# A change to a kernel

A Trainium2 kernel in raw Bass. Each change is traced through the code before it is run; then its result is given, and at the end why.

## The inputs

From the reference program:

~~~python
D_MODEL = 1024
BATCH = 1
SEQ = 256
DEPTH = 1
GRID_W = 64
CTX_LEN = 256
HEAD_DIM = 64
ATTN_HEADS = 8
ATTN_KV_HEADS = 2
GQA_GROUP = ATTN_HEADS // ATTN_KV_HEADS
RET_HEADS = 8
ATTN_WIDTH = ATTN_HEADS * HEAD_DIM
KV_WIDTH = ATTN_KV_HEADS * HEAD_DIM
RET_WIDTH = RET_HEADS * HEAD_DIM
MIX_WIDTH = ATTN_WIDTH + RET_WIDTH
IN_PROJ_WIDTH = ATTN_WIDTH + 2 * KV_WIDTH + 4 * RET_WIDTH
SPLITS = (ATTN_WIDTH, ATTN_WIDTH + KV_WIDTH, ATTN_WIDTH + 2 * KV_WIDTH,
          ATTN_WIDTH + 2 * KV_WIDTH + RET_WIDTH, ATTN_WIDTH + 2 * KV_WIDTH + 2 * RET_WIDTH,
          ATTN_WIDTH + 2 * KV_WIDTH + 3 * RET_WIDTH)
FFN_HIDDEN = -(-8 * D_MODEL // (3 * 256)) * 256
N_MOD = 6
QBLOCK = 128
RET_CHUNK = 128
ROPE_BASE = 10000.0
ATTN_SCALE = HEAD_DIM ** -0.5
EPS = 1e-6
D_MIX = D_MODEL
HGRN_W = D_MIX // 2
CONV_W = D_MIX - HGRN_W
HGRN_HEADS = 4
HGRN_DV = HGRN_W // HGRN_HEADS
HGRN_DK = 128
HGRN_F = HGRN_HEADS * HGRN_DK
CONV_GROUPS = 8
CONV_K = 3
CHUNK = 64
def setup_inputs(seed=0):
    out = dict(first_inputs(seed))
    for name, value in second_inputs(seed + 1).items():
        if name != "x":
            out[name + "_2"] = value
    return out
def setup_inputs(seed=0):
    import zlib
    import numpy as np
    out = dict(_drawn_inputs(seed))
    spreads = {}
    factors = {'g_post_mix': 2.733,
     'g_post_ffn': 2.841,
     'q_norm_g': 8.0,
     'k_norm_g': 8.0,
     'ffn1_norm_2': 5.902,
     'mix_norm_2': 2.919,
     'lb_param_2': 8.0,
     'hgrn_out_norm_2': 8.0,
     'xattn_norm_2': 8.0,
     'mem_norm_2': 8.0,
     'ffn2_norm_2': 24.046,
     'final_norm_2': 8.085}
    for name, (base, spread) in spreads.items():
        noise = np.random.default_rng([zlib.crc32(name.encode()), seed]).standard_normal(out[name].shape)
        drawn = base * np.exp(spread * noise) if base else spread * noise
        out[name] = __import__('jax').numpy.asarray(drawn.astype(out[name].dtype))
    for name, factor in factors.items():
        out[name] = (out[name] * factor).astype(out[name].dtype)
    return out
~~~

## The kernel

This version passes the check below. Parts that the changes do not touch are left out, as marked.

~~~python
from contextlib import ExitStack
import math
import numpy as np
import concourse.bass as bass
from concourse import mybir
F32 = mybir.dt.float32
F32R = mybir.dt.float32r
I32 = mybir.dt.int32
ALU = mybir.AluOpType
ACT = mybir.ActivationFunctionType
AX = mybir.AxisListType
P = 128
T = 256
TB = T // P
D = 1024
KC = D // P
HD = 64
HEADS = 8
KV_HEADS = 2
GROUP = HEADS // KV_HEADS
PAIRS = HEADS // 2
# ... lines 22 to 98 left out
def shape_constants():
    i = np.arange(P, dtype=np.float32)
    ident = np.eye(P, dtype=np.float32)
# ... lines 102 to 128 left out
class BankPlan:
# ... lines 130 to 133 left out
    def streamed(self, name, bank):
        self.of[name] = (bank, self.fills[bank], None)
        self.fills[bank] += 1
    def signalled(self, name, bank):
        self.of[name] = (bank, self.fills[bank], self.signals[bank])
        self.fills[bank] += 1
        self.signals[bank] += 1
FIRST_T = [(stage, q) for stage in ("xT", "ctxT") for q in range(4)]
def plan_banks():
    plan = BankPlan()
# ... lines 144 to 152 left out
        for tb in range(TB):
            for half in range(2):
                plan.streamed(("down", f, tb, half), tb * 2 + half)
    def four_transposes(stage, banks=(4, 5, 6, 7)):
# ... lines 157 to 159 left out
        for tb in range(TB):
# ... lines 161 to 173 left out
        plan.streamed(("vr", tile), b)
# ... lines 175 to 178 left out
    for tb in range(TB):
# ... lines 180 to 183 left out
    for tb in range(TB):
        plan.streamed(("qr", tb), 1 + tb)
    plan.signalled(("kaT", 0), 0)
    plan.signalled(("modT", 2), 7)
    for q in range(2):
        plan.signalled(("qaT", q), 3 + q)
    for tb in range(TB):
        plan.streamed(("gr", tb), [5, 2][tb])
    for q in range(2):
        plan.signalled(("qrT", q), [4, 7][q])
    for p in range(ATT_PAIRS):
        for kv in range(KV_HEADS):
            plan.signalled(("scores", p, kv), [[0, 1], [6, 3]][p % 2][kv])
# ... lines 197 to 206 stand in the diff
    for q in range(4):
        plan.signalled(("gain_row", q), 6 + q % 2)
    for q in range(2):
        plan.signalled(("mixT", q), 2 * q)
    values(0, [6, 7])
    four_transposes("ffn0T", (4, 5, 2, 3))
    ffn(0)
# ... lines 214 to 217 left out
    for part, banks in [("zf", [0, 1]), ("zq", [2, 3]), ("zi", [0, 1]), ("zc", [2, 3]), ("zu", [0, 1]),
                        ("zb", [2, 3]), ("uT", [0, 1]), ("zg", [0, 1])]:
# ... lines 220 to 223 left out
        for tb, bank in enumerate(banks):
# ... lines 225 to 245 left out
        for tb in range(TB):
# ... lines 247 to 249 left out
        for tb in range(TB):
# ... lines 251 to 255 left out
    for half in range(2):
        for tb in range(TB):
# ... lines 258 to 260 left out
        for tb in range(TB):
# ... lines 262 to 265 left out
def two_blocks_kernel(nc, io):
    plan = plan_banks()
# ... lines 268 to 270 left out
    def sem(name):
        if name not in named:
            named[name] = sems.enter_context(nc.semaphore(name))
        return named[name]
    with sems, stack:
        def sb(name, shape, dt=F32):
            return stack.enter_context(nc.sbuf_tensor(name, shape, dt))
# ... lines 278 to 283 left out
        xn = sb("xn", [P, TB, D])
# ... lines 285 to 310 left out
        ident = fixed[:, 0:P]
# ... lines 312 to 327 left out
        arena = sb("arena", [P, ARENA])
        def carve(start, *shape):
            n = int(np.prod(shape))
            assert start + n <= ARENA, (start, n)
            v = arena[:, start:start + n]
            if len(shape) == 2:
                return v.rearrange("p (a b) -> p a b", b=shape[1])
            if len(shape) == 3:
                return v.rearrange("p (a b c) -> p a b c", b=shape[1], c=shape[2])
            return v
        at = 4096
        qaT, kaT = carve(0, PAIRS, T), carve(1024, KV_HEADS, 4 * P)
        qrT = carve(2048, PAIRS, T)
        krT = xn[:].rearrange("p b d -> p (b d)").rearrange("p (h t) -> p h t", t=T)
        mem_in = memV
        const1 = carve(at, N_CONST1); at += N_CONST1
        vr = carve(at, 4, 512); ctx_in = carve(at, TB, D); at += 2048
        kava = carve(at, 4, 256); at += 1024
        staged = carve(at, 4, 512)
        decay_arg, decay_mat = carve(at, P), carve(at + 384, 384)
        decay_mats = [decay_mat]
        q_decs, q_decayeds = [carve(at + 768, 2, T)], [carve(at + 1280, 2, T)]; at += 2048
        krn_qrn = carve(at, UNIT)
        krn = carve(at, TB, 512); y_mix = carve(at, TB, D); at += 1024
        qrn = carve(at, TB, 512); at += 1024
        qan = carve(at, TB, 512); at += 1024
        k_fb = carve(at, 2, TB, 512)
        ret_p, probs = carve(at, 2, 2 * T), carve(at + 1024, 2, 512); at += 2048
        prob_bufs = [probs, krn]
        gain_diag = [qrn.rearrange("p a n -> p (a n)"), qan.rearrange("p a n -> p (a n)")]
# ... lines 358 to 363 stand in the diff
        ka_all = carve(at, 4, P); at += 512
# ... lines 365 to 370 stand in the diff
        head_rms = sb("head_rms", [P, 16])
        head_rstd = sb("head_rstd", [P, 16])
        row_max = sb("row_max", [P, 16])
        row_sum = sb("row_sum", [P, 16])
        row_inv = sb("row_inv", [P, 16])
        def c1(name, a=0, b=None):
            lo, hi = CONST1[name]
            return const1[:, lo + a:(lo + b if b is not None else hi)]
        gate = carve(2 * 2 * UP * T, 3, TB, 256)
        y_ffn = carve(2 * 2 * UP * T + 3 * TB * 256, TB, D)
# ... lines 381 to 402 left out
        bank = [stack.enter_context(nc.psum_tensor(f"bank{b}", [P, 512], F32)) for b in range(8)]
# ... lines 404 to 413 left out
        def free(eng, name):
            b, k, _ = plan.of[name]
            if k:
                eng.wait_ge(bank_read[b], k)
            return bank[b]
        def filled(eng, name):
            b, _, s = plan.of[name]
            eng.wait_ge(bank_full[b], s + 1)
            return bank[b]
        def read_out(eng, name):
            b, k, _ = plan.of[name]
            eng.wait_ge(bank_read[b], k + 1)
        def bank_of(name):
            return bank[plan.of[name][0]]
        def full_sem(name):
            return bank_full[plan.of[name][0]]
        def read_sem(name):
            return bank_read[plan.of[name][0]]
# ... lines 432 to 437 left out
        def heads_bc(ap, n, d):
            return ap.unsqueeze(2).to_broadcast([P, n, d])
        def over_heads(ap, n, d):
            return ap.unsqueeze(1).to_broadcast([P, n, d])
# ... lines 442 to 455 left out
        def _(sp):
# ... lines 457 to 507 left out
            sp.dma_start(io["out"][0], xn[:, 0, :]).then_inc(sem("stored"), 16)
            sp.wait_ge(sem("first_half_out"), 1)
            sp.dma_start(io["out"][1][:, 0:512], xn[:, 1, 0:512]).then_inc(sem("stored"), 16)
            sp.wait_ge(sem("out_ready"), 3)
            sp.dma_start(io["out"][1][:, 512:1024], xn[:, 1, 512:1024]).then_inc(sem("stored"), 16)
            sp.wait_ge(sem("stored"), 16 * 3)
        @block.scalar
        def _(act):
            def high_part(v_slot, u_slot, loads, used, waits=True):
# ... lines 517 to 519 left out
                act.activation(w_hi[:, v_slot, :], raw[:, u_slot, :], ACT.Copy).then_inc(hi_ready, 1)
# ... lines 521 to 535 left out
            def norm_stats(src, ready):
# ... lines 537 to 541 left out
                act.activation(squares_out[0], src[:, 0, :], ACT.Square, accum_out=ssq[:, 0:1]).then_inc(sem("norm_ss_a"), 1)
# ... lines 543 to 547 left out
            def context_norm():
# ... lines 549 to 552 left out
                for tb, junk, done in ((0, squares_out[0], "norm_ss_a"), (1, ropes_ab, "norm_ss_v")):
                    act.activation(junk, ctx_in[:, tb, :], ACT.Square, accum_out=ssq[:, tb:tb + 1]).then_inc(sem(done), 1)
# ... lines 555 to 558 left out
                for tb, done in ((0, "xn_a"), (1, "xn_v")):
                    act.activation(ctx_in[:, tb, :], ctx_in[:, tb, :], ACT.Copy, scale=rstd[:, tb:tb + 1]).then_inc(sem(done), 1)
            def norm_scale(src, dst):
                act.activation(dst[:, 0, :], src[:, 0, :], ACT.Copy, scale=rstd[:, 0:1]).then_inc(sem("xn_a"), 1)
# ... lines 563 to 579 left out
            def copy_out(name, dst, func=ACT.Copy, n=512, scale=1.0):
                act.activation(dst, bank_of(name)[:, 0:n], func, scale=scale).then_inc(read_sem(name), 1)
# ... lines 582 to 626 left out
            def queries_out(name, dst, qs=(0, 1)):
                for q in qs:
                    b = filled(act, (name, q))
                    act.activation(dst[:, 2 * q:2 * q + 2, :].rearrange("p a t -> p (a t)"), b[:, :], ACT.Copy)\
                        .then_inc(read_sem((name, q)), 1)
# ... lines 632 to 638 left out
                copy_out(("vr", tile), vr[:, tile, :])
# ... lines 640 to 649 left out
            for q in range(2):
# ... lines 651 to 655 left out
                ins.then_inc(read_sem(("krT", q)), 1)
# ... lines 657 to 669 left out
            ins.then_inc(read_sem(("kaT", 0)), 1)
# ... lines 671 to 677 left out
            def attention_probs(p):
                act.wait_ge(sem("neg_max"), p + 1)
                for kv in range(KV_HEADS):
                    s = 2 * p + kv
                    if p >= 2:
                        filled(act, ("probsT", p - 2, kv))
                    act.activation(prob_bufs[p % 2][:, kv, :], bank_of(("scores", p, kv))[:, :], ACT.Exp, scale=HD ** -0.5,
                                   bias=row_max[:, s:s + 1], accum_out=row_sum[:, s:s + 1]).then_inc(read_sem(("scores", p, kv)), 1)
            def decays(r):
                act.wait_ge(sem("decay_arg"), r + 1)
                if r >= 2:
                    read_out(act, ("ret_scores", r - 2))
                m = decay_mats[r % 2]
                act.activation(m[:, 0:P], c1("bwd_dist", 0, P), ACT.Exp, scale=lg_rows[:, 8 + r:9 + r])
                act.activation(m[:, 2 * P:3 * P], c1("fwd_dist", 2 * P, 3 * P), ACT.Exp, scale=lg_rows[:, r:r + 1])
# ... lines 693 to 703 stand in the diff
                    copy_out(("memV", c, tb), memV[:, tb, c * 512:(c + 1) * 512])
            for p in range(2):
                attention_probs(p)
            split_to(W_OUT + 2)
            queries_out("qrT", qrT)
            act.wait_ge(sem("rope_done"), 8)
            used(W_IN + 10)
            for tb in range(TB):
                copy_out(("gr", tb), silu_gr[:, tb, :])
            for p in range(ATT_PAIRS):
                for kv in range(KV_HEADS):
# ... lines 715 to 717 left out
                    act.activation(probsT_bufs[p % 2][:, kv, :], b[:, :], ACT.Copy).then_inc(read_sem(("probsT", p, kv)), 1)
# ... lines 719 to 723 left out
            filled(act, ("probsT", ATT_PAIRS - 1, 1))
            decays(1)
            act.wait_ge(sem("att_step"), ATT_PAIRS)
            for tb in range(TB):
                act.activation(hT_hi[:, 0:4, tb * P:(tb + 1) * P], bank_of(("att", tb))[:, :].rearrange("p (a t) -> p a t", t=P),
                               ACT.Copy).then_inc(sem("T_hi"), 1)
            for r in range(2, HEADS):
                if r % 2 == 0:
                    query_decays(r)
# ... lines 733 to 744 stand in the diff
            split_T("mixT", n=2, first=4)
            for q in range(4):
                b = filled(act, ("gain_row", q))
                act.activation(gain_row(q // 2, q % 2), b[:, :], ACT.Copy)\
                    .then_inc(read_sem(("gain_row", q)), 1)
            split_to(W_V[0] + 2)
# ... lines 751 to 769 left out
            def ffn(f):
                up, dn = W_UP[f], W_DN[f]
                def silu_gate(c, before):
                    act.wait_ge(split_used, before)
# ... lines 774 to 778 left out
                def gate_hi(c, full, at):
                    act.wait_ge(bank_full[6], full)
                    act.activation(gT_hi[:, at, :] if isinstance(at, slice) else gT_hi[:, bass.ds(at, 2), :],
                                   bank[6][:, :].rearrange("p (a t) -> p a t", t=T), ACT.Copy).then_inc(sem("gateT_hi"), 1)
# ... lines 783 to 849 left out
            def level_decays(p, blk):
                for hp in range(2):
# ... lines 852 to 855 left out
                    act.activation(dec_sets[p % 2][:, :, at:at + 256].rearrange("p l (h t) -> p h l t", t=P),
                                   b[:, :].rearrange("p (h l t) -> p h l t", l=2, t=P), ACT.Exp)\
                        .then_inc(read_sem(("decay", p, blk, hp)), 1)
# ... lines 859 to 866 left out
            for q in range(2):
                b = filled(act, ("hqT", q))
                act.activation(hqT[:, q * 512:(q + 1) * 512], b[:, :], ACT.Copy, scale=P ** -0.5)\
                    .then_inc(read_sem(("hqT", q)), 1)
            for q in range(2):
                b = filled(act, ("hkT", q))
                act.activation(hkT[:, q * 512:(q + 1) * 512], b[:, :], ACT.Copy).then_inc(read_sem(("hkT", q)), 1)
# ... lines 874 to 877 left out
            for step in range(8):
# ... lines 879 to 886 left out
                if step == LEVELS - 2:
                    for j in range(2):
                        b = filled(act, f"uT{j}")
                        act.activation(uT.rearrange("p (c t) -> p c t", t=T + 2)[:, 2 * j:2 * j + 2, 2:T + 2],
                                       b[:, :].rearrange("p (c t) -> p c t", t=T), ACT.Copy).then_inc(read_sem(f"uT{j}"), 1)
# ... lines 892 to 899 left out
            act.activation(crossT, b[:, :], ACT.Copy).then_inc(read_sem("cross"), 1)
            streamed_out(6, "zg", silu_zg, ACT.Silu)
            for blk in range(TB):
                b = filled(act, ("hgrn", blk))
                act.activation(hgrn_sq[blk], b[:, :], ACT.Square).then_inc(sem("hgrn_sq"), 1)
# ... lines 905 to 916 left out
            def mem_queries_T(c):
                for q in (2 * c, 2 * c + 1):
                    b = filled(act, ("mqT", q))
                    act.activation(mqT[:, 2 * q:2 * q + 2, :].rearrange("p a t -> p (a t)"), b[:, :], ACT.Copy)\
                        .then_inc(read_sem(("mqT", q)), 1)
            def mem_probs(h):
# ... lines 923 to 929 left out
                ins.then_inc(read_sem(("mscores", h)), 1)
            def mem_probs_T(h):
# ... lines 932 to 934 left out
                act.activation(mprobsT[:, h % 2, :], b[:, :], ACT.Copy).then_inc(read_sem(("mprobsT", h)), 1)
# ... lines 936 to 965 left out
            act.activation(xn[:, 1, 0:512], xn[:, 1, 0:512], ACT.Copy, scale=row_rstd[:, 1:2]).then_inc(sem("first_half_out"), 1)
        @block.vector
        def _(dve):
            chained = [0]
            def chain(ins):
                chained[0] += 1
                ins.then_inc(sem("dve_chain"), 1)
                dve.wait_ge(sem("dve_chain"), chained[0])
# ... lines 974 to 990 left out
            def norm_stats(src, ready, low=0):
# ... lines 992 to 994 left out
                dve.tensor_tensor_reduce(out=squares_out[0], in0=src[:, 1, :], in1=src[:, 1, :], scale=1.0, scalar=0.0,
                                         op0=ALU.mult, op1=ALU.add, accum_out=ssq[:, 1:2]).then_inc(sem("norm_ss_v"), 1)
# ... lines 997 to 1005 left out
            def shifted_T_parts(parts):
# ... lines 1007 to 1021 left out
                def low(n, name, shift, hi, lo):
                    dve.wait_ge(sem("full_T"), n + 1)
                    k = slice(2 * name[1], 2 * name[1] + 2)
                    dve.tensor_tensor(lo[:, k, :], shift_buf(n), hi[:, k, :].bitcast(F32), ALU.subtract)\
                        .then_inc(read_sem(name), 1)
# ... lines 1027 to 1032 left out
            def split_T(stage, gain=None, shift=None, hi=hT_hi, lo=hT_lo, n=4, first=0, qs=None):
# ... lines 1034 to 1036 left out
                for q in qs or range(n):
# ... lines 1038 to 1041 left out
                    if gain is None:
                        k = slice(first + 2 * q, first + 2 * q + 2)
                        dve.tensor_tensor(lo[:, k, :], b[:, :].rearrange("p (a t) -> p a t", t=T),
                                          hi[:, k, :].bitcast(F32), ALU.subtract).then_inc(read_sem(name), 1)
                    else:
# ... lines 1047 to 1051 left out
                        ins.then_inc(read_sem(name), 1)
            ropes = [0]
            def rope(src, cos, sin, dst, n, scratch=(rope_a, rope_b)):
# ... lines 1055 to 1063 left out
                dve.tensor_tensor(dst, a, b, ALU.add).then_inc(sem("rope_done"), 1)
                ropes[0] += 1
                dve.wait_ge(sem("rope_done"), ropes[0])
            heads = lambda ap: ap.rearrange("p (h d) -> p h d", d=HD)
# ... lines 1068 to 1074 left out
            def mod_columns(g):
                b = filled(dve, ("modT", g))
                dve.tensor_tensor(mod[:, 16 * g:16 * g + 16, :].rearrange("p (j b) c -> p j b c", b=4),
                                  b[:, :].rearrange("p (b j r) -> p j b r", b=4, j=4)[:, :, :, 0:2],
                                  col("b_mod", 16 * g, 16 * g + 16).rearrange("p (j b) -> p j b", b=4).unsqueeze(3)
                                  .to_broadcast([P, 4, 4, 2]), ALU.add).then_inc(read_sem(("modT", g)), 1)
# ... lines 1081 to 1092 left out
            dve.tensor_tensor(a_mix[:], a_mix[:], heads_bc(col("g_pre_mix"), 8, 2), ALU.mult).then_inc(sem("mix_cols"), 1)
# ... lines 1094 to 1111 left out
            for n, base in ((0, 0), (1, HD)):
# ... lines 1113 to 1118 left out
                chain(dve.tensor_tensor(sn[:, :, half:HD], sin_t[:, :, half:HD], over_heads(g[:, 0:half], TB, half), ALU.mult))
            dve.wait_ge(sem("ctx_decay"), 4)
            chain(dve.tensor_scalar(ctx_decay[:], ctx_decay[:], HD ** -0.5, None, ALU.mult))
            read_out(dve, ("ctxT", 3))
            filled(dve, ("ctxT", 3))
            for e in range(2):
                other = slice(64 * (1 - e), 64 * (1 - e) + 64)
                dve.memset(state.rearrange("p a (n e) c -> p a n e c", e=2)[other, :, :, e, :], 0.0)
                dve.memset(krT.rearrange("p (n e) t -> p n e t", e=2)[other, :, e, :], 0.0)
            low_to(W_IN + 4)
            read_out(dve, ("kr", 1))
# ... lines 1130 to 1135 stand in the diff
                    ins = dve.tensor_tensor(heads(k_fb[:, fb, jb, :]), heads(staged[:, 2 + jb, :]),
                                            heads_bc(ctx_decay[:, 2 * fb + jb, :], HEADS, HD), ALU.mult)
# ... lines 1138 to 1143 stand in the diff
            chain(dve.tensor_tensor(sq, kava[:, :, 0:P], kava[:, :, 0:P], ALU.mult))
            dve.reduce_sum(head_ss[:, 0:8], rope_a.rearrange("p (h d) -> p h d", d=HD), AX.X).then_inc(sem("ka_ss"), 1)
            low_to(W_IN + 8)
            dve.wait_ge(sem("ka_rms"), 1)
            chain(dve.reciprocal(head_rstd[:, 0:8], head_rms[:, 0:8]))
            for tile in range(4):
                ins = dve.tensor_tensor(heads(kava[:, tile, 0:P]), heads(kava[:, tile, 0:P]),
                                        heads_bc(head_rstd[:, 2 * tile:2 * tile + 2], 2, HD), ALU.mult)
            chain(ins)
            for tile in range(2):
                dve.tensor_tensor(heads(ka_all[:, tile, :]), heads(kava[:, 2 + tile, 0:P]),
# ... lines 1155 to 1168 left out
            ins.then_inc(read_sem("states"), 1)
# ... lines 1170 to 1188 left out
            def decay_of(r):
# ... lines 1190 to 1193 left out
                dve.scalar_tensor_tensor(out=decay_arg, in0=c1("bwd_dist", P, 2 * P), scalar=lg_rows[:, 8 + r:9 + r], in1=decay_arg,
                                         op0=ALU.mult, op1=ALU.add).then_inc(sem("decay_arg"), 1)
# ... lines 1196 to 1209 left out
            def gain_diagonal(g):
                dve.tensor_tensor(gain_diag[g].rearrange("p (k t) -> p k t", t=P), over_heads(ident, KC, P),
                                  heads_bc(gain_col[:, g, :], KC, P), ALU.mult).then_inc(sem(f"gain_diag{g}"), 1)
# ... lines 1213 to 1231 left out
            for p in range(ATT_PAIRS):
                if p >= 2:
                    normalise(p)
                if p + 2 < ATT_PAIRS:
                    negative_max(p + 2)
                if p in LOW_PAIRS:
                    low_half(W_OUT + 1, LOW_PAIRS.index(p))
                if p == 4:
                    gain_diagonal(0)
# ... lines 1241 to 1264 stand in the diff
                if r + 2 < HEADS:
                    decay_of(r + 2)
                if r in LOW_HEADS:
                    low_half(W_OUT + 2, LOW_HEADS.index(r))
                if r == 1:
                    for tb in range(TB):
                        hi_seen[0] += 1
                        dve.wait_ge(sem("T_hi"), hi_seen[0])
# ... lines 1273 to 1286 stand in the diff
            ins.then_inc(sem("ret_var"), 1)
            dve.wait_ge(sem("ret_rms"), 1)
# ... lines 1289 to 1295 stand in the diff
            low_to(W_V[0] + 2)
            def post_norm(y, name, g):
                n = norms[0]
                norms[0] += 1
                read_out(dve, ("gain_row", 2 * g + 1))
                for c in range(2):
                    product_done(dve, name, c)
                    d = slice(c * 512, (c + 1) * 512)
# ... lines 1304 to 1319 left out
                for tb, c in order:
                    xs = x[:, tb, c * 512:(c + 1) * 512]
                    dve.scalar_tensor_tensor(out=xs, in0=y[:, tb, c * 512:(c + 1) * 512], scalar=rstd[:, tb:tb + 1],
                                             in1=xs, op0=ALU.mult, op1=ALU.add).then_inc(read_sem((*name, tb, c)), 1)
# ... lines 1324 to 1328 left out
            def add_to_x(name, scale=None, low=None):
                for c in range(2):
# ... lines 1331 to 1333 left out
                    for tb in range(TB):
                        key = (*name, tb, c)
                        xs = x[:, tb, c * 512:(c + 1) * 512]
                        dve.scalar_tensor_tensor(out=xs, in0=bank_of(key)[:, :], scalar=1.0 if scale is None else scale,
                                                 in1=xs, op0=ALU.mult, op1=ALU.add).then_inc(read_sem(key), 1)
            def ffn(f):
# ... lines 1340 to 1372 left out
                if f == 1:
                    dve.wait_ge(sem("lb_loaded"), 16)
                    chain(dve.tensor_tensor(lb, lb_p[:, 0, :], lb_p[:, 1, :], ALU.max))
                    dve.tensor_tensor(lb_p[:], lb_p[:], over_heads(lb, 2, 512), ALU.subtract).then_inc(sem("lb_diff"), 1)
# ... lines 1377 to 1406 left out
            dve.tensor_scalar(hk[:], fgate[:], -1.0, 1.0, ALU.mult, ALU.add).then_inc(sem("fgate"), 1)
# ... lines 1408 to 1412 left out
            def keep_pairs(level, name):
                for blk in range(TB):
                    b = filled(dve, (*name, blk))
                    dve.copy_predicated(sc(blk), mask(level + 1), b[:, :].rearrange("p (h t) -> p h t", t=P))\
                        .then_inc(read_sem((*name, blk)), 1)
# ... lines 1418 to 1447 left out
            def gated_convolution():
                for j in range(2):
                    b = filled(dve, f"bT{j}")
                    dve.tensor_tensor(conv[:, 2 * j:2 * j + 2, :], conv[:, 2 * j:2 * j + 2, :],
                                      b[:, :].rearrange("p (c t) -> p c t", t=T), ALU.mult).then_inc(read_sem(f"bT{j}"), 1)
            for level in range(LEVELS):
# ... lines 1454 to 1465 left out
                if level == 4:
                    dve.wait_ge(split_used, W_IN2 + 10)
                    read_out(dve, ("zc", 1))
                    for tb in range(TB):
                        dve.scalar_tensor_tensor(out=zc_sb[:, tb, :], in0=bank_of(("zu", tb))[:, :], scalar=rstd[:, tb:tb + 1],
                                                 in1=zc_sb[:, tb, :], op0=ALU.mult, op1=ALU.mult).then_inc(read_sem(("zu", tb)), 1)
# ... lines 1472 to 1487 left out
            for blk in range(TB):
                b = bank_of(("hgrn", blk))
                v = xn[:, blk, 0:512]
                dve.tensor_tensor(v.rearrange("p (h d) -> p h d", d=P), b[:, :].rearrange("p (h d) -> p h d", d=P),
                                  heads_bc(head_rstd[:, 4 * blk:4 * blk + 4], 4, P), ALU.mult)\
                    .then_inc(read_sem(("hgrn", blk)), 1)
# ... lines 1494 to 1501 left out
            for h in range(MEM_HEADS):
# ... lines 1503 to 1505 left out
                dve.tensor_scalar(row_max[:, s], row_max[:, s], -(MEM_HD ** -0.5), None, ALU.mult).then_inc(sem("neg_max"), 1)
            def mem_scaled(h2):
# ... lines 1508 to 1511 left out
                for tb in range(TB):
                    b = bank_of(("matt", h2, tb))
                    dve.tensor_tensor(xn[:, tb, h2 * 512:(h2 + 1) * 512].rearrange("p (h d) -> p h d", d=MEM_HD),
                                      b[:, :].rearrange("p (h d) -> p h d", d=MEM_HD),
                                      heads_bc(inv[:, :, tb], 2, MEM_HD), ALU.mult)\
                        .then_inc(read_sem(("matt", h2, tb)), 1)
# ... lines 1518 to 1526 left out
            def last_add(tb, c):
                key = ("down", 2, tb, c)
                xs = x[:, tb, c * 512:(c + 1) * 512]
                dve.scalar_tensor_tensor(out=xs, in0=bank_of(key)[:, :], scalar=0.5, in1=xs, op0=ALU.mult, op1=ALU.add)\
                    .then_inc(read_sem(key), 1)
# ... lines 1532 to 1556 left out
            dve.tensor_tensor(xn[:, 1, 0:512], x[:, 1, 0:512], rows[:, 0, 0:512], ALU.mult).then_inc(sem("last_gained"), 1)
# ... lines 1558 to 1561 left out
        def _(pe):
# ... lines 1563 to 1629 left out
            def transposes(stage, src, n=4, qs=None):
                for q in qs or range(n):
# ... lines 1632 to 1636 left out
                    ins.then_inc(full_sem((stage, q)), 1)
# ... lines 1638 to 1654 left out
            def mod_T(g):
# ... lines 1656 to 1659 left out
                ins.then_inc(full_sem(("modT", g)), 1)
            def first_transposes(names):
                for stage, q in names:
# ... lines 1663 to 1667 left out
                    ins.then_inc(full_sem((stage, q)), 1)
# ... lines 1669 to 1754 left out
                    products(True, w_hi)
                    pe.wait_ge(split_ready, v + 1)
                    products(False, w_lo, stop=True).then_inc(split_used, 1)
            def context_T():
                pe.wait_ge(sem("xn_a"), 3)
                pe.wait_ge(sem("xn_v"), 3)
# ... lines 1761 to 1767 stand in the diff
                        o = b[64 * (h % 2):64 * (h % 2) + 64, fb * 256 + (h // 2) * HD:fb * 256 + (h // 2 + 1) * HD]
                        for jb in range(TB):
                            ins = pe.matmul(o, k_fb[:, fb, jb, h * HD:(h + 1) * HD], vr[:, 2 + jb, h * HD:(h + 1) * HD],
                                            start=(jb == 0), stop=(jb == 1))
                ins.then_inc(full_sem("states"), 1)
            def queries_T():
# ... lines 1774 to 1776 left out
            outs = [free(pe, ("kr", t)) for t in range(2)]
# ... lines 1778 to 1788 left out
            def scores(p):
                j, tb = p // 2, p % 2
                for kv in range(KV_HEADS):
                    half = slice(64 * kv, 64 * kv + 64)
                    b = free(pe, ("scores", p, kv))
                    pe.matmul(b[:, :], qaT[half, j, tb * P:(tb + 1) * P], kaT[half, kv, :],
                              start=True, stop=True).then_inc(full_sem(("scores", p, kv)), 1)
# ... lines 1796 to 1798 left out
            before = {9: {1: queries_T}, 10: {1: retention_queries_T}}
            j = 2
            for part, units, tiles in [("vr", 2, both), ("kava", 1, both), ("qa", 2, both[:2]), ("qr", 2, both[:2]),
                                       ("gr", 2, both[:2])]:
                for e in range(units):
# ... lines 1804 to 1814 left out
                    if j == 7:
# ... lines 1816 to 1819 left out
                        ins.then_inc(full_sem(("kaT", 0)), 1)
# ... lines 1821 to 1852 left out
            def weighted(p):
                j, tb = p // 2, p % 2
                for kv in range(KV_HEADS):
                    read_out(pe, ("probsT", p, kv))
                b = free(pe, ("att", tb))
                for kb, tile in enumerate((2, 3, 0, 1)):
                    for kv in range(KV_HEADS):
                        ins = pe.matmul(b[64 * kv:64 * kv + 64, j * P:(j + 1) * P], kava[:, tile, 192 * kv:192 * kv + 64],
# ... lines 1861 to 1879 stand in the diff
                if p >= 2:
                    weighted(p - 2)
                for kv in range(KV_HEADS):
                    pe.wait_ge(sem("probs_ready"), 2 * p + kv + 1)
                    b = free(pe, ("probsT", p, kv))
                    for kb in range(4):
                        ins = pe.transpose(b[:, kb * P:(kb + 1) * P], prob_bufs[p % 2][:, kv, kb * P:(kb + 1) * P], ident)
# ... lines 1887 to 1911 stand in the diff
            for q in range(2):
                b = free(pe, ("mixT", q))
                for e in range(2):
                    for tb in range(TB):
                        k = 4 + 2 * q + e
                        ins = pe.transpose(b[:, e * T + tb * P:e * T + (tb + 1) * P], xn[:, tb, k * P:(k + 1) * P], ident)
                ins.then_inc(full_sem(("mixT", q)), 1)
            for q in range(4):
# ... lines 1920 to 1922 left out
                pe.matmul(b[:, :], ones, gain_diag[q // 2][:, (q % 2) * 512:(q % 2 + 1) * 512], start=True, stop=True)\
                    .then_inc(full_sem(("gain_row", q)), 1)
# ... lines 1925 to 1928 left out
            def ffn(f, stage, after_high=None, behind=None):
# ... lines 1930 to 1941 left out
                def gate_T(c, reads, before):
                    for tb in range(TB):
                        pe.wait_ge(bank_read[(c % 3) * 2 + tb], reads[tb])
                    pe.wait_ge(bank_read[6], before)
# ... lines 1946 to 2002 left out
            for name, src in (("hqT", hq), ("hkT", hk)):
                for blk in range(TB):
# ... lines 2005 to 2007 left out
                    ins.then_inc(full_sem((name, blk)), 1)
            def decay_sums(p, blk):
# ... lines 2010 to 2012 left out
                for hp in range(2):
# ... lines 2014 to 2019 left out
                    ins.then_inc(full_sem(("decay", p, blk, hp)), 1)
            def pair_scores(level):
                pe.wait_ge(sem("level_decayed"), level + 1)
                buf = qk_dec(level)
                if level == LEVELS:
# ... lines 2025 to 2028 left out
                    ins.then_inc(full_sem("cross"), 1)
                    return
                for blk in range(TB):
# ... lines 2032 to 2035 left out
                    ins.then_inc(full_sem(("pairs", level, blk)), 1)
            def positions_last(name, src):
                for j in range(2):
# ... lines 2039 to 2043 left out
                    ins.then_inc(full_sem(f"{name}{j}"), 1)
# ... lines 2045 to 2050 left out
            for blk in range(TB):
# ... lines 2052 to 2055 left out
                ins.then_inc(full_sem(("diag", blk)), 1)
# ... lines 2057 to 2079 left out
            for blk in range(TB):
# ... lines 2081 to 2087 left out
                ins.then_inc(full_sem(("hgrn", blk)), 1)
# ... lines 2089 to 2113 left out
            def mem_scores(h):
# ... lines 2115 to 2119 left out
                ins.then_inc(full_sem(("mscores", h)), 1)
            def mem_probs_T(h):
# ... lines 2122 to 2127 left out
                ins.then_inc(full_sem(("mprobsT", h)), 1)
# ... lines 2129 to 2173 left out
def lay_out(a):
# ... lines 2175 to 2186 left out
    kr, vr, qa, qr, gr = (cut(w_in, at) for at in (1280, 1792, 0, 768, 2304))
# ... lines 2188 to 2243 left out
~~~

## The check

Each version is built for the chip and then run in the instruction-level simulator with its race detector on. The run must end, and the outputs must be finite and agree with the reference within bounds. A version can fail by a data race, a semaphore race, a deadlock, NaN or inf, wrong values, a read of memory that it has not written, or a refusal by the build. The simulator fills memory that was never written with NaN and refuses most reads of bytes that still belong to an earlier tile.

## Change 1, to the kernel above

~~~diff
--- before.py
+++ after.py
@@ -197,10 +197,12 @@
             plan.signalled(("probsT", p, kv), [2, 7][kv])
     plan.streamed(("att", 0), 4)
     plan.streamed(("att", 1), 5)
-    plan.streamed(("ret", 0), 0)
-    plan.streamed(("ret", 1), 2)
+    for q in range(2):
+        plan.signalled(("retT", q), 2 * q)
     for r in range(HEADS):
-        plan.signalled(("ret_scores", r), 1 + 2 * (r % 2))
+        plan.signalled(("ret_scores", r), [[1, 3], [6, 7]][r // 2 % 2][r % 2])
+    for tb in range(TB):
+        plan.signalled(("ret", tb), 6 + tb)
     for c in range(2):
         for tb in range(TB):
             plan.streamed(("mix_out", tb, c), [[4, 5], [1, 3]][tb][c])
@@ -358,6 +360,8 @@
         decay_mats.append(probs[:, 0, 0:384])
         rope_a, rope_b, ropes_ab = carve(at, 512), carve(at + 512, 512), carve(at, 1024); probsT = carve(at, 2, 4 * P); at += 1024
         probsT_bufs = [ret_p, probsT]
+        ret_ps = [ret_p, krn]
+        retained_T = carve(0, 2, 512)
         q_decs.append(probsT[:, 0, :].rearrange("p (a t) -> p a t", t=T))
         q_decayeds.append(probsT[:, 1, :].rearrange("p (a t) -> p a t", t=T))
         silu_gr = carve(at, TB, 512); tables = carve(at, 4, TB * HD); at += 1024
@@ -365,6 +369,7 @@
         twice = ka_all[:, 0, :]
         state = shifted_T[:].rearrange("p a (h c) -> p a h c", c=HD)
         ctx_decay = sb("ctx_decay", [P, 4, HEADS])
+        value_mean = sb("value_mean", [P, 4, HEADS])
         lg_rows = sb("lg_rows", [P, 16])
         lg_pairs = sb("lg_pairs", [P, 8])
         head_ss = sb("head_ss", [P, 16])
@@ -693,11 +698,14 @@
                 act.activation(m[:, P:2 * P], decay_arg, ACT.Exp).then_inc(sem("decay_mat"), 1)
             def query_decays(r):
                 if r >= 4:
-                    act.wait_ge(sem("q_decayed"), r - 2)
+                    act.wait_ge(sem("q_decayed"), r // 2 - 1)
                 q_dec = q_decs[r // 2 % 2]
                 act.activation(q_dec[:, 0, :], c1("from_start"), ACT.Exp, scale=lg_pairs[:, r // 2:r // 2 + 1])
                 act.activation(q_dec[:, 1, :], c1("to_end"), ACT.Exp, scale=lg_pairs[:, 4 + r // 2:5 + r // 2])\
                     .then_inc(sem("q_dec"), 1)
+            def retained_out(q):
+                b = filled(act, ("retT", q))
+                act.activation(retained_T[:, q, :], b[:, :], ACT.Copy).then_inc(read_sem(("retT", q)), 1)
             def values_out(c):
                 used(W_V[c] + 1)
                 for tb in range(TB):
@@ -733,12 +741,14 @@
                 decays(r)
                 if r == 2:
                     split_to(W_OUT + 3)
+            retained_out(0)
             act.activation(silu_gr[:].rearrange("p a n -> p (a n)"), silu_gr[:].rearrange("p a n -> p (a n)"), ACT.Silu)\
                 .then_inc(sem("silu_gr"), 1)
             load_table(ACT.Sqrt)
+            retained_out(1)
             for tb in range(TB):
-                act.wait_ge(sem("ret_centred"), tb + 1)
-                act.activation(probs[:, tb, :], xn[:, tb, 512:1024], ACT.Square).then_inc(sem("ret_sq"), 1)
+                b = filled(act, ("ret", tb))
+                act.activation(probs[:, tb, :], b[:, :], ACT.Square).then_inc(sem("ret_sq"), 1)
             act.wait_ge(sem("ret_var"), 1)
             act.activation(head_rms[:, :], head_ss[:, :], ACT.Sqrt, scale=1.0 / HD, bias=eps[:, 0:1])\
                 .then_inc(sem("ret_rms"), 1)
@@ -1130,6 +1140,11 @@
             for tb in range(TB):
                 rope(staged[:, tb, :], c1("rope_cos", tb * HD, (tb + 1) * HD), c1("rope_sin", tb * HD, (tb + 1) * HD),
                      heads(krn[:, tb, :]), HEADS)
+            def centre_values(tile):
+                v = heads(vr[:, tile, :])
+                chain(dve.reduce_sum(value_mean[:, tile, :], v, AX.X))
+                chain(dve.tensor_scalar(value_mean[:, tile, :], value_mean[:, tile, :], -1.0 / HD, None, ALU.mult))
+                dve.tensor_tensor(v, v, heads_bc(value_mean[:, tile, :], HEADS, HD), ALU.add).then_inc(sem("vr_centred"), 1)
             read_out(dve, ("kr", 3))
             for fb in range(2):
                 for jb in range(TB):
@@ -1138,6 +1153,9 @@
             ins.then_inc(sem("kr_done"), 1)
             low_to(W_IN + 5)
             low_to(W_IN + 7)
+            read_out(dve, ("vr", 3))
+            for tile in (2, 3, 0, 1):
+                centre_values(tile)
             mod_columns(1)
             read_out(dve, ("kava", 3))
             sq = rope_a.rearrange("p (a b) -> p a b", b=P)
@@ -1241,24 +1259,21 @@
                 if p >= ATT_PAIRS - 2:
                     decay_of(p - (ATT_PAIRS - 2))
             for r in range(HEADS):
+                n = r // 2
                 if r % 2 == 0:
-                    dve.wait_ge(sem("q_dec"), r // 2 + 1)
+                    dve.wait_ge(sem("q_dec"), n + 1)
                     read_out(dve, ("qrT", 1))
-                    if r >= 4:
-                        dve.wait_ge(sem("ret_step"), r - 2)
-                    q_decayed, q_dec = q_decayeds[r // 2 % 2], q_decs[r // 2 % 2]
-                    for fb in range(2):
-                        dve.tensor_tensor(q_decayed[:, fb, :], qrT[:, r // 2, :], q_dec[:, fb, :], ALU.mult)\
-                            .then_inc(sem("q_decayed"), 1)
+                    if n >= 2:
+                        dve.wait_ge(sem("ret_step"), n - 1)
+                    dve.tensor_tensor(q_decayeds[n % 2], over_heads(qrT[:, n, :], 2, T), q_decs[n % 2], ALU.mult)\
+                        .then_inc(sem("q_decayed"), 1)
                 dve.wait_ge(sem("decay_mat"), r + 1)
                 m = decay_mats[r % 2]
                 b = filled(dve, ("ret_scores", r))
                 if r == 0:
                     dve.wait_ge(sem("att_step"), ATT_PAIRS - 1)
-                if r >= 2:
-                    dve.wait_ge(sem("ret_step"), r - 1)
                 for jb in range(TB):
-                    ins = dve.scalar_tensor_tensor(out=ret_p[:, r % 2, jb * T:(jb + 1) * T], in0=b[:, jb * T:(jb + 1) * T],
+                    ins = dve.scalar_tensor_tensor(out=ret_ps[n % 2][:, r % 2, jb * T:(jb + 1) * T], in0=b[:, jb * T:(jb + 1) * T],
                                                    scalar=HD ** -0.5, in1=m[:, (1 - jb) * P:(3 - jb) * P],
                                                    op0=ALU.mult, op1=ALU.mult)
                 ins.then_inc(read_sem(("ret_scores", r)), 1)
@@ -1273,14 +1288,6 @@
                         t = slice(tb * P, (tb + 1) * P)
                         dve.tensor_tensor(hT_lo[:, 0:4, t], bank_of(("att", tb))[:, :].rearrange("p (a t) -> p a t", t=P),
                                           hT_hi[:, 0:4, t].bitcast(F32), ALU.subtract).then_inc(read_sem(("att", tb)), 1)
-            dve.wait_ge(sem("ret_step"), HEADS)
-            for tb in range(TB):
-                b = bank_of(("ret", tb))
-                chain(dve.reduce_sum(row_max[:, tb * 8:tb * 8 + 8], heads(b[:, :]), AX.X))
-                chain(dve.tensor_scalar(row_max[:, tb * 8:tb * 8 + 8], row_max[:, tb * 8:tb * 8 + 8], -1.0 / HD, None, ALU.mult))
-                ins = dve.tensor_tensor(heads(xn[:, tb, 512:1024]), heads(b[:, :]),
-                                        heads_bc(row_max[:, tb * 8:tb * 8 + 8], HEADS, HD), ALU.add)
-                ins.then_inc(sem("ret_centred"), 1)
             for tb in range(TB):
                 dve.wait_ge(sem("ret_sq"), tb + 1)
                 ins = dve.reduce_sum(head_ss[:, tb * 8:tb * 8 + 8], heads(probs[:, tb, :]), AX.X)
@@ -1289,7 +1296,8 @@
             chain(dve.reciprocal(head_rstd[:, :], head_rms[:, :]))
             for tb in range(TB):
                 v = xn[:, tb, 512:1024]
-                chain(dve.tensor_tensor(heads(v), heads(v), heads_bc(head_rstd[:, tb * 8:tb * 8 + 8], HEADS, HD), ALU.mult))
+                chain(dve.tensor_tensor(heads(v), heads(bank_of(("ret", tb))[:, :]),
+                                        heads_bc(head_rstd[:, tb * 8:tb * 8 + 8], HEADS, HD), ALU.mult))
                 dve.wait_ge(sem("silu_gr"), 1)
                 dve.tensor_tensor(v, v, silu_gr[:, tb, :], ALU.mult).then_inc(read_sem(("ret", tb)), 1)
             split_T("mixT", n=2, first=4)
@@ -1761,7 +1769,7 @@
                 first_transposes(FIRST_T[4:6])
             def states():
                 pe.wait_ge(sem("kr_done"), 1)
-                read_out(pe, ("vr", 3))
+                pe.wait_ge(sem("vr_centred"), 4)
                 b = free(pe, "states")
                 for fb in range(2):
                     for h in range(HEADS):
@@ -1861,19 +1869,33 @@
                                         probsT_bufs[p % 2][:, kv, kb * P:(kb + 1) * P], start=(j == 0 and kb == 0),
                                         stop=(j == GROUP - 1 and kb == 3))
                 ins.then_inc(sem("att_step"), 1)
-            def retained(r):
-                read_out(pe, ("ret_scores", r))
-                pe.wait_ge(sem("q_decayed"), 2 * (r // 2) + 2)
+            def retained(n):
+                heads = (2 * n, 2 * n + 1)
+                for r in heads:
+                    read_out(pe, ("ret_scores", r))
+                pe.wait_ge(sem("q_decayed"), n + 1)
                 read_out(pe, "states")
-                for ib in range(TB):
-                    o = free(pe, ("ret", ib))[:, r * HD:(r + 1) * HD]
-                    for jb in range(TB):
-                        pe.matmul(o, ret_p[:, r % 2, jb * T + ib * P:jb * T + (ib + 1) * P], vr[:, jb, r * HD:(r + 1) * HD],
-                                  start=(jb == 0), stop=False)
-                    for fb in range(2):
-                        ins = pe.matmul(o, q_decayeds[r // 2 % 2][:, fb, ib * P:(ib + 1) * P], state[:, fb, r, :],
-                                        start=False, stop=(fb == 1))
-                ins.then_inc(sem("ret_step"), 1)
+                b = free(pe, ("retT", n // 2))
+                o = [b[64 * e:64 * e + 64, n % 2 * T:(n % 2 + 1) * T] for e in range(2)]
+                for jb in range(TB):
+                    for e, r in enumerate(heads):
+                        pe.matmul(o[e], vr[:, jb, r * HD:(r + 1) * HD], ret_ps[n % 2][:, e, jb * T:(jb + 1) * T],
+                                  start=(n % 2 == 0 and jb == 0), stop=False)
+                for fb in range(2):
+                    for e, r in enumerate(heads):
+                        ins = pe.matmul(o[e], state[:, fb, r, :], q_decayeds[n % 2][:, fb, :], start=False,
+                                        stop=(n % 2 == 1 and fb == 1))
+                        if fb == 1 and e == 0 and n % 2:
+                            ins.then_inc(sem("ret_step"), 1)
+                ins.then_inc(full_sem(("retT", n // 2)) if n % 2 else sem("ret_step"), 1)
+            def retained_rows():
+                for q in range(2):
+                    read_out(pe, ("retT", q))
+                for tb in range(TB):
+                    b = free(pe, ("ret", tb))
+                    for n in range(PAIRS):
+                        ins = pe.transpose(b[:, n * P:(n + 1) * P], retained_T[:, n // 2, n % 2 * T + tb * P:n % 2 * T + (tb + 1) * P], ident)
+                    ins.then_inc(full_sem(("ret", tb)), 1)
             for p in range(ATT_PAIRS):
                 if p + 2 < ATT_PAIRS:
                     scores(p + 2)
@@ -1887,25 +1909,29 @@
                     ins.then_inc(full_sem(("probsT", p, kv)), 1)
             for p in (ATT_PAIRS - 2, ATT_PAIRS - 1):
                 weighted(p)
-            def retention_scores(r):
-                b = free(pe, ("ret_scores", r))
+            def retention_scores(n):
+                heads = (2 * n, 2 * n + 1)
+                banks = [free(pe, ("ret_scores", r)) for r in heads]
                 for jb in range(TB):
-                    ins = pe.matmul(b[:, jb * T:(jb + 1) * T], krT[:, r, jb * P:(jb + 1) * P], qrT[:, r // 2, :],
-                                    start=True, stop=True)
-                ins.then_inc(full_sem(("ret_scores", r)), 1)
-            def mix_out(half, c):
+                    for e, r in enumerate(heads):
+                        half = slice(64 * e, 64 * e + 64)
+                        ins = pe.matmul(banks[e][:, jb * T:(jb + 1) * T], krT[half, r, jb * P:(jb + 1) * P], qrT[half, n, :],
+                                        start=True, stop=True)
+                        if jb == 1:
+                            ins.then_inc(full_sem(("ret_scores", r)), 1)
+            def mix_out(half, c, before={}):
                 v = W_OUT + 2 * half + c
                 outs = [(free(pe, ("mix_out", tb, c)) if half == 0 else bank_of(("mix_out", tb, c))) for tb in range(TB)]
                 unit(v, v + 1, [(hT_hi, hT_lo, tb, outs[tb]) for tb in range(TB)], range(4 * half, 4 * half + 4), 512,
-                     half == 0, half == 1)
+                     half == 0, half == 1, before)
             for q in range(2):
                 read_out(pe, ("qrT", q))
             retention_scores(0)
-            for r in range(HEADS):
-                if r + 1 < HEADS:
-                    retention_scores(r + 1)
-                retained(r)
-            mix_out(0, 0)
+            for n in range(PAIRS):
+                if n + 1 < PAIRS:
+                    retention_scores(n + 1)
+                retained(n)
+            mix_out(0, 0, {1: retained_rows})
             mix_out(0, 1)
             for q in range(2):
                 read_out(pe, ("ret", q))
~~~

### Trace

1. Diff, in order.
   - Plan: `retT` on banks 0 and 2; `ret_scores` on 1,3,6,7 alternating; `ret` on 6,7, now signalled.
   - Buffers: `ret_ps = [ret_p, krn]`, `retained_T = carve(0, 2, 512)`, new `value_mean` [P,4,8].
   - ACT: `q_decayed` threshold `r // 2 - 1`; `retained_out`; Square reads the `ret` bank.
   - DVE: `centre_values` on `vr`; one `q_decayed` increment per pair; `ret_step` thresholds changed; the centring block removed; the final product reads PSUM.
   - PE: `states` waits `vr_centred`; `retained` works per pair and transposed; `retained_rows`; half-row scores; `mix_out` passes `before`.

2. Bank plan. Scores run r=0..7 on banks 1,3,6,7,1,3,6,7. Then `ret` takes 6 and 7, and `gain_row` takes 6 and 7 after it. `retT` takes 0 and 2, then `mixT` takes 0 and 2. The PE code issues them in that order per bank. Each fill has one read increment: `ret_scores` from DVE, `retT` from `retained_out`, `ret` from the silu product. Counts agree.

3. Do the accumulating groups in `retT` survive one another? Pair n=0 writes columns 0:256 with `start=(n % 2 == 0 and jb == 0)`, once for partitions 0-63 and once for 64-127. The Trainium skill's PSUM page says a first matmul clears the written bits of the whole 2 KiB bank over its quadrants only. Thus the e=0 and e=1 clears do not touch each other. Pair n=1 writes columns 256:512 without start, finds bits clear and overwrites at jb=0, then adds. Pairs 2 and 3 repeat this in bank 2. The sums hold.

4. Shapes and values. `vr[:, jb, r*HD:...]` is [128,64], moving `ret_ps[...][:, e, jb*T:(jb+1)*T]` is [128,256], so the output is [64,256], head dimension by time. The state matmul has the same output shape. `retained_rows` transposes [128,128] blocks into columns `n*P`, so head 2n+e lands at column 64(2n+e), as `heads` expects. The value means commute with both linear sums, so centring `vr` before `states` and before the intra-chunk product centres the outputs. Scores use half the rows; `krT` was zeroed on the other half, so dropping them loses nothing, and the two row tiles go to different banks.

5. `centre_values` on DVE. It waits `read_out(dve, ("vr", 3))`; `reduce_sum` and the scaling are chained before `value_mean` is read. PE waits `vr_centred` at 4 before its first printed `vr` read, and `retained` follows on the same queue. Could this block? The DVE calls `low_to(W_IN + 7)` first, while `vr` is units j=2 and 3, and the new wait needs no later DVE work in the printed lines. The body of `low_to` is left out.

6. Is `krn` free when DVE writes `ret_ps[1]` at r=2? `krn` is `prob_bufs[1]`, last read by the transposes of p=7. At r=0 DVE waited `att_step` at 7, signalled by `weighted(6)`, which PE issues after those transposes. The skill's TensorE page has matmuls completing in program order, so `krn` is free. `retained_T` overlays `qaT` (1024 elements); its last readers, `scores(7)`, precede the `retT` signal that ACT awaits.

7. `q_decayed` counts. DVE increments to 1,2,3,4. ACT waits 1 at r=4 and 2 at r=6, before overwriting `q_decs[0]` and `q_decs[1]`. PE waits n+1 before reading. These match the buffers.

8. `ret_step` protects `q_decayeds[n % 2]` and `ret_ps[n % 2]`: "dve.wait_ge(sem("ret_step"), n - 1)" at n>=2. First trip, n=0 on PE: n is even, so the last matmul (fb=1, e=1) increments `ret_step` to 1. DVE at n=2 waits for 1 and rewrites buffer 0. All readers of pair 0 are complete. That case closes.

9. Middle trip, n=1. The order in the fb loop is (fb0,e0), (fb0,e1), (fb1,e0), (fb1,e1). The line `if fb == 1 and e == 0 and n % 2:` puts the increment on (fb1,e0), so `ret_step` reaches 2 there. The following matmul (fb1,e1) has `q_decayeds[1][:, 1, :]` as its moving operand and increments only the full semaphore of `("retT", 0)`. DVE at n=3 waits for `ret_step` 2 and then writes the whole of `q_decayeds[1]`, both fb halves.

10. Does another wait order that write behind (fb1,e1)? Before the write at r=6 DVE waits for `q_dec` 4, `qrT` and `ret_step` 2. `q_dec` 4 comes from `query_decays(6)`, which needs only `q_decayed` 2. The preceding ACT steps, `decays(2)` to `decays(5)`, need `decay_arg` and reads of scores 0 to 3. DVE's last score wait before the write is for scores 4 and 5, filled by `retention_scores(2)`, which PE issues before `retained(1)`. `filled` for scores 6, issued after `retained(1)`, stands after the write in the same trip. ACT's wait on `retT` 0 is in `retained_out(0)`, after the loop. The `low_half` body is left out, but no printed line ties it to `retained(1)`.

11. Can program order on PE stand in? Completion in order says (fb1,e1) ends after (fb1,e0), the wrong direction: the semaphore fires when the earlier one ends, with the later one possibly still streaming 256 columns. The write after read is therefore unordered. The intra-chunk reads of `ret_ps[1]` all precede (fb1,e0), so that buffer remains safe. At n=3 the same early increment brings `ret_step` to 4, which nobody awaits.

12. Tail. ACT's Square waits for `filled` of `ret`; DVE reads that bank only after `ret_sq` and `ret_rms`; `gain_row` waits for the read count. `decay_mats[1]` in `probs` is last read at r=7, before PE's `retained(3)`, which precedes the Square writes. `retained_rows` needs ACT's `retained_out(1)`, which needs only `retained(3)`. No cycle appears; the body of `unit` is left out.

13. Weighing. Banks, sums and the other reuses close. The unordered pair is PE's last matmul of `retained(1)` reading `q_decayeds[1][:, 1, :]` against DVE's write at n=3. It stands on every schedule as a missing edge, even where timing would leave the numbers right, so a race report is expected first.

Verdict before the run: it fails with a data race (chance of passing: 17 in 100).

### Result

The version failed with a data race.

~~~text
RaceCondition: Single-core race (core 0)
WRITE(arena) without proper synchronization with prior op READ(arena) which is PE instruction #1018, but this WRITE is only synchronized with PE instructions through #1017.
Prior Instruction I-3942 :  PE Matmult out=[dt.float32@bank0_set+33024:[[512, 64], [1, 256]]] in=[dt.float32@arena_set+16644:[[18440, 128], [1, 256]], dt.float32@shifted_T_set+704:[[1024, 128], [1, 64]]] start_tensor_calc=False stop_tensor_calc=True tile_size=(128, 64) tile_position=(0, 64)  update:S[bank0_full]++1
Current Instruction I-1816 : DVE TensorTensor wait:S[ret_step]>=2 out=[dt.float32@arena_set+16388:[[18440, 128], [1, 512]]] in=[dt.float32@arena_set+2816:[[18440, 128], [0, 2], [1, 256]], dt.float32@arena_set+15876:[[18440, 128], [1, 512]]] op=AluOpType.mult  update:S[q_decayed]++1
~~~

## Trying a fix

Step 9 found this fault: message instruction #1018 is the unannounced (fb1, e1) matmul, updating bank0_full, while `ret_step>=2` covers only #1017. DVE's n=3 write must wait for `("retT", 0)`'s full signal; the odd early `ret_step` increments, including n=3's, then go.

~~~diff
--- before.py
+++ after.py
@@ -1264,6 +1264,8 @@
                     dve.wait_ge(sem("q_dec"), n + 1)
                     read_out(dve, ("qrT", 1))
-                    if n >= 2:
-                        dve.wait_ge(sem("ret_step"), n - 1)
+                    if n == 2:
+                        dve.wait_ge(sem("ret_step"), 1)
+                    if n == 3:
+                        filled(dve, ("retT", 0))
                     dve.tensor_tensor(q_decayeds[n % 2], over_heads(qrT[:, n, :], 2, T), q_decs[n % 2], ALU.mult)\
                         .then_inc(sem("q_decayed"), 1)
@@ -1886,6 +1888,4 @@
                         ins = pe.matmul(o[e], state[:, fb, r, :], q_decayeds[n % 2][:, fb, :], start=False,
                                         stop=(n % 2 == 1 and fb == 1))
-                        if fb == 1 and e == 0 and n % 2:
-                            ins.then_inc(sem("ret_step"), 1)
                 ins.then_inc(full_sem(("retT", n // 2)) if n % 2 else sem("ret_step"), 1)
             def retained_rows():
~~~

The full signal of `retT` 0 fires on the last matmul of pair 1, so every read of `q_decayeds[1]` precedes the write. That matmul needs only earlier DVE work, so no cycle arises. `ret_step` now counts 1 and 2, and the printed wait needs 1. Later increments of bank 0 come from PE in order. A left-out `ret_step` wait or a fault in the tail remains possible, but pass is likelier. Chance of passing: 88 in 100.

The patched version passed the check.

The run confirms that the reported write is now ordered behind pair 1's last matmul, and the check reported no second fault; the patched version was not run on a chip. The patch cures the fault and gives up no part of the change. Dropping the early increments was not tested alone. `ret_step` could instead sit on each pair's last matmul, with `retained_out` waiting for counts 2 and 4 and `retT` planned with `streamed`, so that the later `mixT` waits on banks 0 and 2 do not count its signals; this was not run.

## Why change 1 failed

A buffer may be rewritten only behind the last matmul that reads it; the message applies this rule to the write. Before the change each head's last matmul incremented `ret_step`, and DVE waited for `r - 2`, which covered both heads of the pair. On the chip the Trainium skill's TensorE page says matmuls start and end in program order, so the earlier one's semaphore does not cover the later. Whether DVE would overtake its reads was not run.

The trace in hindsight. Steps 9 to 11 decide the case, and the result confirms their reader, writer and semaphore value. Step 10 left the `low_half` body open and did not mention `split_to(W_OUT + 3)`, which ACT calls at r=2; the message settles both, since it found no order behind the last matmul. Steps 5 and 12 left `low_to` and `unit` open; the patched version ran to its end, so neither blocks there. Step 11's claim that `ret_ps[1]` stays safe fits the message, which names only the `q_decayeds[1]` write.

To carry over. When a loop is regrouped so that one matmul of a group carries a buffer-release increment, check that it is, or completes after, the last reader of every byte the waiting engine overwrites, or that another wait covers the rest, for odd and even trips separately.
